# A change to a kernel

A Trainium2 kernel in raw Bass. Each change is traced through the code before it is run; then its result is given, and at the end why.

## The inputs

From the reference program:

~~~python
D_MODEL = 1024
BATCH = 1
SEQ = 512
DEPTH = 2
CTX_LEN = 256
GRID_W = 64
N_POOL_GROUPS = 4
POOL_GROUP = 128
POOL_WIDTH = N_POOL_GROUPS * POOL_GROUP
POOL_WINDOWS = (2, 4, 8, 16)
GLA_HEADS = 4
GLA_DK = 64
GLA_DV = 128
GLA_KW = GLA_HEADS * GLA_DK
GLA_VW = GLA_HEADS * GLA_DV
GATE_RANK = 16
GATE_TAU = 16.0
CHUNK = 64
D_FF = 2816
N_MOD = 9
EPS = 1e-6
OFF_K = 0
OFF_V = OFF_K + GLA_KW
OFF_AF = OFF_V + GLA_VW
OFF_AB = OFF_AF + GATE_RANK
OFF_Q = OFF_AB + GATE_RANK
OFF_R = OFF_Q + GLA_KW
OFF_POOL = OFF_R + GLA_VW
OFF_GP = OFF_POOL + POOL_WIDTH
OFF_GG = OFF_GP + D_MODEL
IN_COLS = OFF_GG + D_MODEL
kernel_name = "hybrid_pool_gla_macaron_dit"
_drawn_inputs = setup_inputs
def setup_inputs(seed: int = 0) -> dict:
    key = jax.random.key(seed)
    ks = jax.random.split(key, 24)
    f32 = jnp.float32
    L = DEPTH
    def nrm(k, shape, fan):
        return jax.random.normal(k, shape, f32) * (fan ** -0.5)
    def near_one(k, shape):
        return 1.0 + 0.02 * jax.random.normal(k, shape, f32)
    def small(k, shape, s):
        return s * jax.random.normal(k, shape, f32)
    return {
        "x": jax.random.normal(ks[0], (BATCH, SEQ, D_MODEL), f32),
        "c": jax.random.normal(ks[1], (BATCH, D_MODEL), f32),
        "ctx": jax.random.normal(ks[2], (BATCH, CTX_LEN, D_MODEL), f32),
        "c_ctx": jax.random.normal(ks[3], (D_MODEL,), f32),
        "w_mod": nrm(ks[4], (L, D_MODEL, N_MOD * D_MODEL), D_MODEL),
        "b_mod": small(ks[5], (L, N_MOD * D_MODEL), 0.02),
        "norm_w": near_one(ks[6], (L, 3, D_MODEL)),
        "ffn1_up": nrm(ks[7], (L, D_MODEL, 2 * D_FF), D_MODEL),
        "ffn1_down": nrm(ks[8], (L, D_FF, D_MODEL), D_FF),
        "w_in": nrm(ks[9], (L, D_MODEL, IN_COLS), D_MODEL),
        "w_af_up": nrm(ks[10], (L, GATE_RANK, GLA_KW), GATE_RANK),
        "b_af": small(ks[11], (L, GLA_KW), 0.1),
        "w_ab_up": nrm(ks[12], (L, GATE_RANK, GLA_KW), GATE_RANK),
        "b_ab": small(ks[13], (L, GLA_KW), 0.1),
        "gla_norm_w": near_one(ks[14], (L, GLA_DV)),
        "pool_w": nrm(ks[15], (L, N_POOL_GROUPS, POOL_GROUP, POOL_GROUP), POOL_GROUP),
        "pool_scale": near_one(ks[16], (L, POOL_WIDTH)),
        "w_br_pool": nrm(ks[17], (L, POOL_WIDTH, D_MODEL), POOL_WIDTH),
        "w_br_gla": nrm(ks[18], (L, GLA_VW, D_MODEL), GLA_VW),
        "w_out": nrm(ks[19], (L, D_MODEL, D_MODEL), D_MODEL),
        "ffn2_up": nrm(ks[20], (L, D_MODEL, 2 * D_FF), D_MODEL),
        "ffn2_down": nrm(ks[21], (L, D_FF, D_MODEL), D_FF),
        "final_norm_w": near_one(ks[22], (D_MODEL,)),
    }
def setup_inputs(seed=0):
    import zlib
    import numpy as np
    out = dict(_drawn_inputs(seed))
    spreads = {}
    factors = {'b_af': 3.124, 'b_ab': 3.597, 'gla_norm_w': 8.0, 'pool_scale': 6.014, 'final_norm_w': 2.82}
    for name, (base, spread) in spreads.items():
        noise = np.random.default_rng([zlib.crc32(name.encode()), seed]).standard_normal(out[name].shape)
        drawn = base * np.exp(spread * noise) if base else spread * noise
        out[name] = __import__('jax').numpy.asarray(drawn.astype(out[name].dtype))
    for name, factor in factors.items():
        out[name] = (out[name] * factor).astype(out[name].dtype)
    return out
~~~

## The kernel

This version passes the check below. Parts that the changes do not touch are left out, as marked.

~~~python
from contextlib import ExitStack
import numpy as np
import concourse.bass as bass
from concourse import mybir
P = 128
D = 1024
SEQ = 512
CTX = 256
NT = SEQ + CTX
DEPTH = 2
GRID_W = 64
GRID_H = SEQ // GRID_W
# ... lines 13 to 39 left out
START_JOBS = 2 * DC // 2
# ... lines 41 to 44 left out
FAST = {(0, 1): 1, (1, 0): 1}
# ... lines 46 to 50 left out
FAST_TERMS = 7
# ... lines 52 to 71 left out
BOTH = ((0, SEQ), (SEQ, CTX))
# ... lines 73 to 76 left out
def make_plan():
    plan, unit, pair, job, fast_pairs = [], 0, 0, START_JOBS, 0
    def add(kind, layer, pairs, ffn=0, third=0, jobs=0, units=None, parts=BOTH, ahead=None, fast=False, lead=0):
        nonlocal unit, pair, job, fast_pairs
        units = 2 * pairs if units is None else units
        plan.append(dict(kind=kind, layer=layer, ffn=ffn, third=third, unit=unit, pair=pair, parts=parts, ahead=ahead,
                         pairs=pairs, units=units, job=job - lead, lead=lead, jobs=jobs, fast=fast, first_fast=fast_pairs))
        unit, pair, job = unit + units, pair + pairs, job + jobs
        fast_pairs += pairs if fast else 0
    def add_ffn(layer, ffn, jobs):
# ... lines 87 to 89 left out
        for t, (_, n) in enumerate(groups):
            add("up", layer, n, ffn, t, jobs[2 * t], parts=parts, lead=2 if t == 0 and (layer, ffn) in ((0, 0), (1, 1)) else 0,
                fast=t >= FAST.get((layer, ffn), len(groups)))
            add("down", layer, DC // 2, ffn, t, jobs[2 * t + 1], parts=parts,
                ahead=BOTH if t == len(groups) - 1 and not end else None)
    for layer in range(DEPTH):
        for ffn in range(2):
            if ffn == 1:
                add("proj", layer, 6, units=17)
                add("gates", layer, 2 * DC, parts=parts_of("gates", layer), jobs=len(GATES_SPOTS[layer]) // 2)
                add("out", layer, DC // 2, parts=parts_of("out", layer),
# ... lines 101 to 145 left out
def build(nc, t):
# ... lines 147 to 241 left out
    slo = lay("slo", [P, 2, DC // 2, P], F32R)
# ... lines 243 to 251 left out
    ssum = lay("ssum", [P, 2, DC // 2, P])
# ... lines 253 to 308 left out
    w_loaded = [sem(f"w_loaded{i}") for i in range(4)]
    hi_split = sem("hi_split")
    lo_split = sem("lo_split")
    w_used = sem("w_used")
# ... lines 313 to 404 left out
    term_sum = sem("term_sum")
    term_hi = sem("term_hi")
    term_lo = sem("term_lo")
    term_done = sem("term_done")
# ... lines 409 to 418 left out
    def repeat(eng, start, end, first, body):
        for i in range(start, min(end, start + first)):
            body(i)
        start += first
# ... lines 423 to 427 left out
    def segments(ph):
        if ph is plan[-1]:
            return [(a, a + 1, False) for a in range(ph["pairs"] // 2)]
        if ph["fast"]:
# ... lines 432 to 478 left out
        before = plan[plan.index(nxt) - 1] if nxt is not plan[0] else nxt
        return before["ahead"] or phase_parts(nxt)
    def tail_slots(ph, s):
        unit = ph["unit"] + DC // 2 + s
# ... lines 483 to 504 left out
        before = sum(p["jobs"] * slabs(p) // 2 for p in plan[:plan.index(ph)])
# ... lines 506 to 511 left out
    def sums_ps(ph):
        n0, n1 = jobs_of(ph)
        nxt = plan[plan.index(ph) + 1]
        return bank(7 if nxt["fast"] and nxt["pair"] % 2 == 0 else 6, SUMS, 4 * (n1 - n0))
# ... lines 516 to 519 left out
    def m_base(l, ffn, third=0):
        return HIDDEN * (2 * l + ffn) + DC * (l + ffn) + sum(n for _, n in groups_of(l, ffn)[:third])
# ... lines 522 to 540 left out
    def fast_next(ph, i, h):
# ... lines 542 to 544 left out
        return nxt if nxt["fast"] else None
# ... lines 546 to 549 left out
    def fast_pairs(ph):
        return range(ph["pairs"] if ph["fast"] else 0)
    def fast_at(ph, j):
        return ph["first_fast"] + j, ph["unit"] + 2 * j, ph["pair"] + j
    def fast_unit(unit):
        return any(ph["unit"] <= unit < ph["unit"] + ph["units"] for ph in plan if ph["fast"])
# ... lines 556 to 561 left out
                    return slice(0, DC), slice(0, 3 * LOW)
        return slice(0, DC), slice(0, P)
    def quarter(unit0, n):
        e = unit0 % 2 if n % 4 < 2 else 1 - unit0 % 2
        return (whi, wlo)[n // 4][:, e, DC // 2 * (n % 2):DC // 2 * (n % 2 + 1)]
    def last_sum(unit0):
        return wsum[:, 1 - unit0 % 2, DC // 2:DC]
    def raw_quarter(unit, part, of=wraw):
        return of[:, unit % 4, DC // 2 * part:DC // 2 * (part + 1)]
    def fast_raw_at(first, unit, r):
        return (raw_quarter(unit, 0), ssum[:, 1], ssum[:, 0], raw_quarter(unit + 1, 0), last_sum(first),
                raw_quarter(unit + 1, 1), raw_quarter(unit, 1))[r]
# ... lines 574 to 579 stand in the diff
        top, bottom = (hhi, hlo, k, k), (hhi, hlo, DC // 2 + k, DC // 2 + k)
        ttop, tbottom = (thi_top, tlo, k, k), (thi_bottom, tlo, k, DC // 2 + k)
        (hi, lo, a, b), t0 = ((top, 0), (ttop, 0), (ttop, HALF), (tbottom, HALF), (bottom, HALF), (tbottom, 0),
                              (bottom, 0))[r]
        return hi[:, a * NT + t0:a * NT + t0 + HALF], lo[:, b * NT + t0:b * NT + t0 + HALF]
    def fast_blocks(top, bottom):
        v, w = top.rearrange("p (k n) -> p k n", n=NT), bottom.rearrange("p (k n) -> p k n", n=NT)
        return w[:, :, HALF:NT], v[:, :, HALF:NT], v[:, :, 0:HALF], w[:, :, 0:HALF]
    def h_part(a, i):
        return h_ready[i % 2], DC * a + i // 2 + 1
    def fill_ps(j, part):
        return bank((3, 5)[j % 2]) if part[0] == 0 else bank(7 if j == FILL - 1 else (4, 2)[j % 2], 0, CTX)
# ... lines 592 to 594 left out
        unit = ph["unit"] + 1
# ... lines 596 to 601 left out
        before = plan[plan.index(ph) - 1] if ph is not plan[0] else ph
# ... lines 603 to 610 left out
    def proj_tensor(pe, l, u0, p0, unit_products, first_pair, inside):
        unit = u0
        for n, units in enumerate(proj_pairs()):
# ... lines 614 to 619 left out
            for s, (what, _, _, _) in enumerate(units):
                outs = [(pt, pair_ps(pair % 2, s, pt)) for pt in parts_of("proj", l, what)]
                mm = unit_products(unit, unit % 2, DC, hhi, hlo, outs, None)
                mm.then_inc(w_used, 1)
# ... lines 624 to 659 left out
    def fill_tensor(pe, l, u0, p0, unit_products):
# ... lines 661 to 666 left out
        for j, (what, _, _, _) in enumerate(fill_units()):
# ... lines 668 to 674 left out
            mm.then_inc(w_used, 1)
# ... lines 676 to 803 left out
    def w_load_count(unit, slot4):
        return 4 * unit + (16 - 4 * slot4)
    def proj_scalar(act, steps, l, u0, p0, split_hi):
        unit = 0
        for n, units in enumerate(proj_pairs()):
            buf = (p0 + n) % 2
            for s, (what, _, _, _) in enumerate(units):
# ... lines 811 to 814 left out
                if what in "ka" and s == len(units) - 1:
                    act.wait_ge(w_used, u0 + unit + 1)
                    act.wait_ge(pair_free, p0 + n)
                    for i, (_, _, m, idx) in enumerate(units):
# ... lines 819 to 842 left out
    def gla_scalar(act, steps, l, u0, p0, split_hi):
# ... lines 844 to 846 left out
        def fill_to(slot):
            nonlocal done
            while done < FILL and SLOTS * (done + 1) + 1 <= slot:
# ... lines 850 to 852 left out
                what, _, _, idx = fill[j]
                act.wait_ge(w_used, u0 + AHEAD + j + 1)
# ... lines 855 to 893 left out
        unit = u0 + AHEAD + 1
# ... lines 895 to 942 left out
    def proj_vector(dve, steps, l, u0, p0, split_lo):
        nc.vector.memset(wup[:], 0.0).then_inc(set_up, 1)
        unit = 0
        for n, units in enumerate(proj_pairs()):
            buf = (p0 + n) % 2
            for s, (what, _, _, idx) in enumerate(units):
# ... lines 949 to 963 left out
                if what in "qv" and s == len(units) - 1:
                    dve.wait_ge(w_used, u0 + unit + 1)
# ... lines 966 to 968 left out
                    for i, (_, _, m, k) in enumerate(units):
# ... lines 970 to 976 left out
                if job == "z":
# ... lines 978 to 980 left out
                    nc.vector.tensor_scalar(z[:, 1, :], ps[:, 3072:3072 + NT], vecs[:, l, row:row + 1], 0.0,
                                            ALU.add, ALU.min).then_inc(misc_free, 1)
# ... lines 983 to 987 left out
                    if d == 0:
                        nc.vector.tensor_tensor_scan(bsum[:, g, :], reset[:], z[:, 1, :], 0.0, ALU.mult,
                                                     ALU.add).then_inc(b_ready, 1)
                    else:
                        steps.link(nc.vector.tensor_tensor_scan(z[:, 2, :], reset[:], z[:, 1, :], 0.0, ALU.mult, ALU.add))
# ... lines 993 to 996 left out
                        nc.vector.tensor_tensor(bsum[:, g, :], z[:, 0, :], z[:, 1, :], ALU.add).then_inc(b_ready, 1)
# ... lines 998 to 1028 left out
    def gla_vector(dve, steps, l, u0, split_lo):
# ... lines 1030 to 1048 left out
        def state_step(pr, s):
# ... lines 1050 to 1053 left out
            for d, order in enumerate((FWD, BWD)):
# ... lines 1055 to 1058 left out
                else:
                    ins = nc.vector.scalar_tensor_tensor(
                        out=states[:, d, nxt, :], in0=states[:, d, ch, :], scalar=dec[:, d, ch:ch + 1],
                        in1=kv, op0=ALU.mult, op1=ALU.add)
            ins.then_inc(kv_used, 1)
        unit = u0 + AHEAD + 1
# ... lines 1065 to 1127 left out
    with ctx:
        block = ctx.enter_context(nc.Block())
        @block.sync
        def _(sp):
# ... lines 1132 to 1144 left out
            def load_mod(ph, job):
                if ph["kind"] == "down" and is_fast(ph):
                    sp.wait_ge(m_ready, m_base(ph["layer"], ph["ffn"], ph["third"] + 1))
                else:
                    at_least(sp, w_used, ph["unit"])
# ... lines 1150 to 1172 left out
            def load_unit(unit, slot, src, k, cols=P):
                if isinstance(unit, int) and fast_unit(unit - 4):
                    sp.wait_ge(w_used, unit - 3)
                else:
                    at_least(sp, lo_split, unit - 3)
                sp.dma_start(wraw[:, slot, 0:k, 0:cols], src).then_inc(w_loaded[slot], 16)
            def load_low(unit, slot, src):
                at_least(sp, lo_split, unit - 3)
                for c in range(3):
                    sp.dma_start(wraw[:, slot, :, c * LOW:(c + 1) * LOW], src
                                 ).then_inc(w_loaded[slot] if c == 2 else low_loaded, 16)
# ... lines 1184 to 1201 left out
            for ph in plan:
# ... lines 1203 to 1210 left out
                if kind == "proj":
                    unit = u0
                    todo = [w for pair in proj_pairs() for w in pair] + fill_units()
                    for what, col, m, _ in todo[:3]:
# ... lines 1215 to 1227 left out
                    for _, col, m, _ in todo[3:]:
# ... lines 1229 to 1234 left out
                for a, b, jobs in segments(ph):
                    def body(i, jobs=jobs):
                        for h in range(2):
# ... lines 1238 to 1251 left out
                            for job, _ in halves_at(ph, i, h, 0, jobs):
                                load_mod(ph, job)
                    repeat(sp, a, b, int(ph is plan[0] and a < 2) or unrolled(ph), body)
                    if ph is plan[-1] and a == 0:
                        sp.wait_ge(w_used, u0)
                        sp.dma_start(w_row[:], t["final_norm_w"].partition_broadcast(P)).then_inc(w_row_loaded, 16)
                for j in fast_pairs(ph):
# ... lines 1259 to 1273 left out
        def _(pe):
# ... lines 1275 to 1297 left out
            def first_pair(unit, buf, parts, a, inside=lambda n_pt, k: None):
                halves = parts is LATENT_HALVES
                def steps_of():
# ... lines 1301 to 1309 left out
                    for n_pt, (t0, _) in enumerate(parts):
# ... lines 1311 to 1314 left out
                for n_pt, k, units in steps_of():
# ... lines 1316 to 1332 left out
                    for s in units:
                        mm = products(s, ((whi, hlo),))
                        if n_pt == len(parts) - 1 and k == DC - 1:
                            mm.then_inc(w_used, 1)
# ... lines 1337 to 1448 left out
            def products_ahead(ph, s, part, kk):
# ... lines 1450 to 1453 left out
                first = part is ph["ahead"][0]
                if first:
# ... lines 1456 to 1463 left out
                if first:
# ... lines 1465 to 1468 left out
                mm.then_inc(ahead_done if first else w_used, 1)
            def fast_tensor(ph):
                unit_at_start = ph["unit"]
                for j in fast_pairs(ph):
                    q, unit, p = fast_at(ph, j)
                    pe.wait_ge(pair_free, p - 1)
                    for r, which in enumerate((0, 1, 2, 3, 2, 3, 0)):
                        out = fast_bank(p, which)
                        if r < FAST_TERMS - 1:
                            pe.wait_ge(term_hi, (FAST_TERMS - 1) * q + r + 1)
# ... lines 1479 to 1492 left out
                        if r < FAST_TERMS - 1:
                            pe.wait_ge(term_lo, (FAST_TERMS - 1) * q + r + 1)
# ... lines 1495 to 1499 left out
                        if r < FAST_TERMS - 1:
                            mm.then_inc(term_done, 1)
                        else:
                            mm.then_inc(w_used, 2)
# ... lines 1504 to 1514 left out
            for n_ph, ph in enumerate(plan):
# ... lines 1516 to 1524 left out
                for a, b, jobs in segments(ph):
                    def body(i, jobs=jobs):
                        for h in range(2):
# ... lines 1528 to 1536 left out
                            for s in range(2):
# ... lines 1538 to 1541 left out
                                first = h == 0 and s == 0
                                if kind == "up":
                                    mm = unit_products(unit, slot, DC, hhi, hlo, outs, None)
                                elif kind == "down":
                                    wait = (m_ready, m_before + 1) if first else None
                                    mm = unit_products(unit, slot, fk, *m_of(ph), outs, wait)
                                elif kind == "out":
                                    wait = (m_ready, m_base_merge(l) + 1) if first else None
# ... lines 1550 to 1559 left out
                                mm.then_inc(w_used, 1)
                                if ph is plan[-1] and s == 0 and i + h:
                                    turn_rows(ph, 2 * i + h - 1)
                                if first and isinstance(i, int) and i == 0 and jobs_pending(ph):
# ... lines 1564 to 1567 left out
                if fast_pairs(ph):
# ... lines 1569 to 1574 left out
        def _(act):
            steps = Steps(act, act_step)
            def split_hi(unit, slot4, slot2, used=None, chunks=DC):
                act.wait_ge(w_loaded[slot4], w_load_count(unit, slot4))
                at_least(act, w_used, unit - 1 if used is None else used)
                k, n = loaded(unit) if chunks == DC else (slice(0, chunks), slice(0, P))
                nc.scalar.activation(whi[:, slot2, k, n], wraw[:, slot4, k, n], ACT.Copy).then_inc(hi_split, 1)
            def split_hi_ahead(ph, s):
                unit = ph["unit"] + DC // 2 + s
                hi, _, slot = tail_slots(ph, s)
                act.wait_ge(w_loaded[unit % 4], w_load_count(unit, unit % 4))
                if s < 2:
                    act.wait_ge(w_used, unit - 1)
                else:
                    act.wait_ge(w_used, ph["unit"])
# ... lines 1590 to 1630 left out
            def hi_chunk(i, a, l, which, parts, tmp):
# ... lines 1632 to 1634 left out
                sh = cond_of(parts[c]) * DEPTH * MODC + l * MODC + 3 * which * DC + j
# ... lines 1636 to 1648 left out
            def t_his(ph, which):
                for n in which:
# ... lines 1651 to 1654 left out
            def fast_hi(ph, j, r):
                q, unit, _ = fast_at(ph, j)
                first = ph["unit"]
                if r in (0, 5, 6):
                    for u in (unit, unit + 1):
                        act.wait_ge(w_loaded[u % 4], w_load_count(u, u % 4))
                else:
                    act.wait_ge(term_sum, 4 * q + (0, 2, 1, 3, 4)[r])
                if j == 0:
                    act.wait_ge(w_used, unit - (1 if r in (0, 1, 4, 5) else 0))
                elif r < FAST_TERMS - 1:
                    act.wait_ge(term_done, (FAST_TERMS - 1) * (q - 1) + r + 1)
                else:
                    act.wait_ge(w_used, unit)
                ins = nc.scalar.activation(quarter(first, r), fast_raw_at(first, unit, r), ACT.Copy)
                if r < FAST_TERMS - 1:
# ... lines 1671 to 1673 left out
            def fast_scalar(ph):
                s0 = m_base(ph["layer"], ph["ffn"], ph["third"]) - DC * (ph["layer"] + ph["ffn"])
                def early_silu(j):
                    q, unit, p = fast_at(ph, j)
                    act.wait_ge(w_used, unit + 2)
                    nc.scalar.activation(stmp_fast[:, 0:HALF], fast_bank(p, 0), ACT.Silu).then_inc(silu_done, 1)
                def m_hi(j):
                    _, _, p = fast_at(ph, j)
                    act.wait_ge(pair_free, p + 1)
                    nc.scalar.activation(mhi_fast[:, j * NT:(j + 1) * NT], mtmp_fast[:, fast_at(ph, j)[0] % 2],
                                         ACT.Copy).then_inc(mhi_done, 1)
                for j in fast_pairs(ph):
                    q, unit, p = fast_at(ph, j)
                    more = j + 1 < ph["pairs"]
# ... lines 1688 to 1691 left out
                    act.wait_ge(term_done, (FAST_TERMS - 1) * q + 1)
                    nc.scalar.activation(u2[:], fast_bank(p, 0), ACT.Copy).then_inc(first_kept, 1)
                    if more:
                        for r in range(4):
                            fast_hi(ph, j + 1, r)
                    else:
                        act.wait_ge(term_done, (FAST_TERMS - 1) * q + 4)
# ... lines 1699 to 1701 left out
                    if more:
# ... lines 1703 to 1715 left out
            def norm_chunk(ph, i):
                nxt, which = following(ph)
                a = 3 * nxt["layer"] + which
                hi_chunk(i, a, nxt["layer"], which, norm_parts(nxt), lambda i: h_row(a, i))
# ... lines 1720 to 1755 left out
            for n_ph, ph in enumerate(plan):
# ... lines 1757 to 1763 left out
                for a, b, jobs in segments(ph):
                    def body(i, jobs=jobs):
                        for h in range(2):
# ... lines 1767 to 1770 left out
                            fast = fast_next(ph, i, h)
                            for s in range(1, 3):
                                if not (isinstance(i, int) and ph is plan[-1] and 2 * i + h == ph["pairs"] - 1 and s == 2) \
                                        and not is_split_ahead(ph, i, h, s) and not is_branch_ahead(ph, i, h, s) \
                                        and not (fast and s == 2):
# ... lines 1776 to 1779 left out
                            if fast:
                                for r in range(FAST_TERMS):
                                    fast_hi(fast, 0, r)
                            if makes_t(ph) and 2 * i + h < 2:
                                t_his(ph, (4 * i + 2 * h, 4 * i + 2 * h + 1))
                            if kind == "up":
                                act.wait_ge(w_used, unit + 2)
# ... lines 1787 to 1793 left out
                            elif kind == "gates" and h == 0:
                                act.wait_ge(w_used, unit + 2)
# ... lines 1796 to 1822 left out
                if fast_pairs(ph):
# ... lines 1824 to 1836 left out
        def _(dve):
# ... lines 1838 to 1847 left out
            def mod_add(ph, job, half):
                n, per = job - START_JOBS, DC // slabs(ph)
                acc, _ = mod_work(ph)
                for k in range(DC // 2 * half, DC // 2 * (half + 1)):
# ... lines 1852 to 1854 left out
                    for c in range(2):
                        if k == 0:
                            ins = nc.vector.tensor_scalar(acc[:, c, :], raw, cond[:, c * DC:c * DC + 1], None, ALU.mult)
                        else:
                            dve.wait_ge(mod_step, MOD_STEPS * n + 2 * k - 1 + c)
                            ins = nc.vector.scalar_tensor_tensor(
                                out=acc[:, c, :], in0=raw, scalar=cond[:, c * DC + k:c * DC + k + 1],
                                in1=acc[:, c, :], op0=ALU.mult, op1=ALU.add)
# ... lines 1863 to 1865 left out
            def mod_reduce(ph, job):
# ... lines 1867 to 1872 left out
                nc.vector.tensor_reduce(red[:].rearrange("p a j n -> p (a j n)")[:, ds(at, JOB_COLS)],
                                        turn.rearrange("p (j n) -> p j n", n=BLK),
                                        mybir.AxisListType.X, ALU.add).then_inc(mod_reduced, 1)
            def mod_finish(ph):
# ... lines 1877 to 1881 left out
                for c in range(2):
                    at = c * DEPTH * MODC + 2 * n0
                    ins = nc.vector.tensor_tensor(
                        modv[:, at:at + 2 * (n1 - n0)].rearrange("p (j h) -> p j h", h=2), sums[:, :, c, :],
                        vecs[:, layer, row:row + 2 * (n1 - n0)].rearrange("p (j h) -> p j h", h=2), ALU.add)
# ... lines 1887 to 1891 left out
            def first_modulation(g):
                dve.wait_ge(mod_sum, START_JOBS // GROUPS * (g + 1))
                halves = lambda v: v.rearrange("p (t j) -> p t j", j=DC)[:, :, 2 * g:2 * g + 2]
                for e in range(2):
                    at = e * DEPTH * MODC
                    ins = nc.vector.tensor_tensor(
                        halves(modv[:, at:at + 2 * DC]),
                        bank(5, 8 * g, 8).rearrange("p (t j c) -> p t j c", t=2, c=2)[:, :, :, e],
                        halves(vecs[:, 0, ROW_BMOD:ROW_BMOD + 2 * DC]), ALU.add)
                ins.then_inc(mod_done, START_JOBS // GROUPS)
                dve.wait_ge(mod_done, START_JOBS // GROUPS * (g + 1))
                for e in range(2):
                    sc = e * DEPTH * MODC + DC + 2 * g
                    steps.link(nc.vector.scalar_tensor_tensor(
                        out=amul[:, e * DC + 2 * g:e * DC + 2 * g + 2], in0=modv[:, sc:sc + 2], scalar=1.0,
                        in1=vecs[:, 0, ROW_NORM + 2 * g:ROW_NORM + 2 * g + 2], op0=ALU.add, op1=ALU.mult))
            def amplitudes(l, which):
                dve.wait_ge(mod_done, mod_needed(l, 3 * which + 2))
                for e in range(2):
                    sc = e * DEPTH * MODC + l * MODC + (3 * which + 1) * DC
                    steps.link(nc.vector.scalar_tensor_tensor(
                        out=amul[:, e * DC:(e + 1) * DC], in0=modv[:, sc:sc + DC], scalar=1.0,
                        in1=vecs[:, l, ROW_NORM + which * DC:ROW_NORM + (which + 1) * DC],
                        op0=ALU.add, op1=ALU.mult))
# ... lines 1916 to 1925 left out
            def rest(i, a, l, which, parts, tmp):
# ... lines 1927 to 1929 left out
                sh = cond_of(parts[e]) * DEPTH * MODC + l * MODC + 3 * which * DC + j
                nc.vector.scalar_tensor_tensor(
                    out=hlo[:, j * NT + t0:j * NT + t0 + m], in0=tmp(i)[:, t0:t0 + m],
                    scalar=modv[:, sh:sh + 1], in1=hhi[:, j * NT + t0:j * NT + t0 + m].bitcast(F32),
                    op0=ALU.add, op1=ALU.subtract).then_inc(h_ready[0], 1)
            def norm_step(i, a, l, which, parts, tmp, factor):
                if i < DC * len(parts):
                    scaled(i, a, parts, tmp, factor)
                if i % 2:
                    rest(i - 1, a, l, which, parts, tmp)
            def norm_chunk(ph, i):
                nxt, which = following(ph)
                a = 3 * nxt["layer"] + which
                norm_step(i, a, nxt["layer"], which, norm_parts(nxt), lambda i: h_row(a, i), ps[:, 3072:3072 + NT])
# ... lines 1944 to 1962 left out
            def update_ahead(ph, s, half):
                part = t0, m = ph["ahead"][half]
                n, p = DC // 2 + s, ph["pair"] + 2 + s // 2
                if half:
                    dve.wait_ge(w_used, ph["unit"] + n + 1)
# ... lines 1968 to 1970 left out
                nc.vector.scalar_tensor_tensor(
                    out=x[:, n * NT + t0:n * NT + t0 + m], in0=bank(3 * (p % 2) + s % 2, 0, m),
                    scalar=gate[:, e * DC + n:e * DC + n + 1], in1=x[:, n * NT + t0:n * NT + t0 + m],
                    op0=ALU.mult, op1=ALU.add).then_inc(pair_free if half and s % 2 else ahead_x, 1)
            def add_last_square(ph):
# ... lines 1976 to 1978 left out
                nc.vector.tensor_tensor(ssq[:, t0:t0 + c], ssq[:, t0:t0 + c], sq[:, 1, t0:t0 + c],
                                        ALU.add).then_inc(sq_used, 1)
            def tail(ph):
                nxt, which = following(ph)
# ... lines 1983 to 1988 left out
                amplitudes(nxt["layer"], which)
# ... lines 1990 to 2011 left out
            def t_sums(ph, which):
                f0 = fast_ffn(ph) - 1
                dve.wait_ge(raw_shifted, DC * (f0 + 1))
                dve.wait_ge(h_ready[1], DC * (3 * ph["layer"] + 2 * ph["ffn"] + 1))
                s22, s12, s11, s21 = fast_blocks(hraw[:, 0:DC // 2 * NT], hraw[:, DC // 2 * NT:])
                for n in which:
                    out, x0, x1, op = ((s22, s12, s22, ALU.subtract), (s12, s11, s12, ALU.subtract),
                                       (s11, s22, s11, ALU.subtract), (s21, s11, s21, ALU.add))[n]
                    nc.vector.tensor_tensor(out, x0, x1, op).then_inc(t_summed, 1)
                    dve.wait_ge(t_summed, 4 * f0 + n + 1)
            def t_los(ph, which):
                for n in which:
                    dve.wait_ge(t_hi, 4 * (fast_ffn(ph) - 1) + n + 1)
                    nc.vector.tensor_tensor(
# ... lines 2026 to 2049 stand in the diff
                first = ph["unit"]
                if r < FAST_TERMS - 1:
# ... lines 2052 to 2058 stand in the diff
                    ins.then_inc(term_lo, 1)
                else:
                    ins.then_inc(lo_split, 2)
            def fast_vector(ph):
                s0 = m_base(ph["layer"], ph["ffn"], ph["third"]) - DC * (ph["layer"] + ph["ffn"])
                m0 = m_base(ph["layer"], ph["ffn"], ph["third"])
                def m_early(j):
                    q = fast_at(ph, j)[0]
                    dve.wait_ge(silu_done, s0 + j + 1)
                    dve.wait_ge(early_b, q + 1)
                    m = mtmp_fast[:, q % 2, 0:HALF]
                    nc.vector.tensor_tensor(m, m, stmp_fast[:, 0:HALF], ALU.mult).then_inc(pair_free, 1)
                def m_lo(j):
                    q = fast_at(ph, j)[0]
# ... lines 2073 to 2076 left out
                for j in fast_pairs(ph):
                    q, unit, p = fast_at(ph, j)
                    done = (FAST_TERMS - 1) * q
                    more = j + 1 < ph["pairs"]
                    early, late = mtmp_fast[:, q % 2, 0:HALF], mtmp_fast[:, q % 2, HALF:NT]
                    if j == 0:
                        fast_lo_term(ph, j, 2)
                        fast_lo_term(ph, j, 3)
                    else:
                        m_early(j - 1)
                        fast_lo_term(ph, j, 4)
                        m_lo(j - 1)
                    dve.wait_ge(term_done, done + 2)
                    dve.wait_ge(first_kept, q + 1)
                    steps.link(nc.vector.tensor_tensor(u2[:], fast_bank(p, 1), u2[:], ALU.add))
                    if j == 0 and jobs_pending(ph):
                        mod_finish(jobs_pending(ph))
                    fast_lo_term(ph, j, 5 if j else 4)
# ... lines 2095 to 2113 stand in the diff
                    dve.wait_ge(late_silu, q + 1)
                    dve.wait_ge(seventh_read, q + 1)
                    nc.vector.tensor_tensor(late, late, stmp_fast[:, HALF:NT], ALU.mult).then_inc(late_m, 1)
                    if more:
                        fast_lo_term(ph, j + 1, 2)
                        fast_lo_term(ph, j + 1, 3)
                    else:
                        split_lo(unit + 2, (unit + 2) % 4, unit % 2)
                m_early(ph["pairs"] - 1)
                m_lo(ph["pairs"] - 1)
            dve.memset(ones[:], 1.0)
            dve.memset(condp[:], 0.0).then_inc(condp_zero, 1)
            dve.memset(eps[:], EPS).then_inc(set_up, 1)
            dve.wait_ge(s_ident, 16)
            steps.link(nc.vector.tensor_tensor(fold[:], ident[:, 0:BLK], ident[:, BLK:2 * BLK], ALU.add))
            for q in (2, 3):
                steps.link(nc.vector.tensor_tensor(fold[:], fold[:], ident[:, BLK * q:BLK * (q + 1)], ALU.add))
            def copy_x(b):
                dve.wait_ge(xt_ready, b + 1)
# ... lines 2133 to 2155 left out
            for n_ph, ph in enumerate(plan):
# ... lines 2157 to 2172 left out
                    make_gates()
                m0 = m_base(l, ph["ffn"], ph["third"])
                s0 = m0 - DC * (l + ph["ffn"])
                for a, b, jobs in segments(ph):
                    def body(i, jobs=jobs):
                        for h in range(2):
                            pair, buf = p0 + 2 * i + h, (p0 + h) % 2
                            unit = u0 + 4 * i + 2 * h
                            if kind == "gates" and h == 0 and isinstance(i, int) and i == 0:
                                gates_ahead_vector(dve, l, buf, lambda: split_lo(unit + 2, (u0 + 2) % 4, u0 % 2, chunks=4))
                            fast = fast_next(ph, i, h)
                            if not is_split_ahead(ph, i, h, 1):
# ... lines 2185 to 2193 stand in the diff
                            if not (isinstance(i, int) and ph is plan[-1] and 2 * i + h == ph["pairs"] - 1) \
                                    and not is_branch_ahead(ph, i, h, 2) and not fast:
                                split_lo(unit + 2, (u0 + 2 * h + 2) % 4, u0 % 2,
                                         chunks=DC if kind != "gates" or h else 4)
                            if h == 0 and isinstance(i, int) and i == 0 and jobs_pending(ph):
                                mod_finish(jobs_pending(ph))
                                if needs_gates:
                                    make_gates()
                            for job, half in halves_at(ph, i, h, 1, jobs):
                                mod_add(ph, job, half)
                            if makes_t(ph):
                                if 2 * i + h < 2:
# ... lines 2206 to 2220 left out
                            elif kind in ("down", "out"):
                                if ph is plan[-1] and 2 * i + h:
                                    weigh_rows(2 * i + h - 1)
                                if ph is not plan[-1]:
                                    dve.wait_ge(w_used, unit + 2)
                                for s in range(2):
                                    n = 4 * i + 2 * h + s
                                    if ph is plan[-1]:
                                        dve.wait_ge(w_used, unit + s + 1)
                                    for t0, m in parts:
                                        e = cond_of((t0, m))
                                        ins = nc.vector.scalar_tensor_tensor(
                                            out=x[:, ds(n * NT + t0, m)], in0=pair_ps(buf, s, (t0, m)),
                                            scalar=gate[:, ds(e * DC + n, 1)], in1=x[:, ds(n * NT + t0, m)],
                                            op0=ALU.mult, op1=ALU.add)
# ... lines 2236 to 2240 left out
                            else:
                                dve.wait_ge(w_used, unit + 2)
# ... lines 2243 to 2249 left out
                                nc.vector.tensor_tensor(mf[:, 1, ds(i * NT, c)], mf[:, 0, ds(i * NT, c)],
                                                        mf[:, 1, ds(i * NT, c)], ALU.add).then_inc(merge_ready, 1)
# ... lines 2252 to 2256 left out
                if fast_pairs(ph):
# ... lines 2258 to 2263 left out
            nc.vector.tensor_reduce(rstd, tok[:, 0:4 * XBLK].rearrange("p (b q) -> p b q", q=4),
                                    mybir.AxisListType.X, ALU.add).then_inc(out_sum, 1)
# ... lines 2266 to 2273 left out
        def _(pool):
            steps = Steps(pool, pool_step)
            def add_squares(j, parts, squares, used):
# ... lines 2277 to 2279 left out
                nc.gpsimd.tensor_tensor(ssq[:, t0:t0 + c], ssq[:, t0:t0 + c], sq[:, j % 2, t0:t0 + c],
                                        ALU.add).then_inc(sq_used, 1)
# ... lines 2282 to 2290 left out
            def windows(n, w, rows):
# ... lines 2292 to 2294 left out
                while k < w:
                    m = n + w - 2 * k
                    steps.link(nc.gpsimd.tensor_tensor(view(1 - i, 0, m), view(i, 0, m), view(i, k, k + m), ALU.add))
# ... lines 2298 to 2304 left out
            def pool_groups(l, p0):
                pool.wait_ge(s_mix, MIX * (l + 1))
                pool.wait_ge(misc_ready, MISC * l + 8)
                for g, w in enumerate(WINDOWS):
                    pool.wait_ge(fill_free, (FILL - 1) * l + g + 1)
                    src = u[:, g, :]
                    if w // 2 >= GRID_H:
                        rows, n = 1, SEQ // 2
                        steps.link(nc.gpsimd.tensor_tensor(racc[:, 0:n], src[:, 0:n], src[:, n:2 * n], ALU.add))
                        while n > GRID_W:
                            n //= 2
                            steps.link(nc.gpsimd.tensor_tensor(racc[:, 0:n], racc[:, 0:n], racc[:, n:2 * n], ALU.add))
                    else:
                        rows = GRID_H
                        steps.link(nc.gpsimd.tensor_copy(racc[:, 0:GRID_W], src[:, 0:GRID_W]))
                        steps.link(nc.gpsimd.tensor_tensor(racc[:, GRID_W:], src[:, GRID_W:SEQ],
                                                           src[:, 0:SEQ - GRID_W], ALU.add))
                        for o in range(-(w // 2), w // 2):
                            if o not in (-1, 0):
                                a, b = max(0, -o) * GRID_W, (GRID_H - max(0, o)) * GRID_W
                                steps.link(nc.gpsimd.tensor_tensor(racc[:, a:b], racc[:, a:b],
                                                                   src[:, a + o * GRID_W:b + o * GRID_W], ALU.add))
# ... lines 2327 to 2339 left out
                        inner = pad_edges(CTX, w, 1)
                        steps.link(nc.gpsimd.tensor_copy(inner, src[:, None, SEQ:NT]))
                        sums, free = windows(CTX, w, 1)
                        half = GRID_W // 2
                        for a, b, rec in ((0, half, recs[:, g, None, GRID_H:GRID_H + half]),
                                          (CTX - half, CTX, recs[:, g, None, GRID_H + half:]),
                                          (half, CTX - half, recs[:, g, None, GRID_H + half - 1:GRID_H + half]
                                           .to_broadcast([P, 1, CTX - 2 * half]))):
                            steps.link(nc.gpsimd.tensor_tensor(free[:, :, a:b], sums[:, :, a:b], rec, ALU.mult))
                        ins = nc.gpsimd.tensor_tensor(src[:, None, SEQ:NT], free, src[:, None, SEQ:NT], ALU.subtract)
                    ins.then_inc(pooled, 1)
                    pool.wait_ge(pooled, 4 * l + g + 1)
# ... lines 2352 to 2359 stand in the diff
                    steps.link(nc.gpsimd.memset(att[:], 0.0))
                    pool.wait_ge(b_ready, 4 * (l + 1))
                    steps.link(nc.gpsimd.memset(qbd[DK:P, :, 0, :], 0.0))
                    nc.gpsimd.memset(qbd[0:DK, :, 1, :], 0.0).then_inc(qbd_zero, 1)
                    pool.wait_ge(qbd_zero, l + 1)
                    steps.link(nc.gpsimd.memset(kpad[CHUNK:P, :, :, 0, :], 0.0))
                    nc.gpsimd.memset(kpad[0:CHUNK, :, :, 1, :], 0.0).then_inc(kpad_zero, 1)
                    pool.wait_ge(kpad_zero, l + 1)
                    pool_groups(l, p0)
                    c = blocks(l) * P
                    for h in range(HEADS):
                        pool.wait_ge(o_used, o_before(l, h // 2) + blocks(l))
# ... lines 2372 to 2378 left out
                elif last_norm_out(ph) and ph is not plan[-1]:
                    pool.wait_ge(w_used, u0 + 2)
# ... lines 2381 to 2383 left out
                    if ph["ahead"]:
                        nxt, which = following(ph)
                        a = 3 * nxt["layer"] + which
# ... lines 2387 to 2428 left out
~~~

## The check

Each version is built for the chip and then run in the instruction-level simulator with its race detector on. The run must end, and the outputs must be finite and agree with the reference within bounds. A version can fail by a data race, a semaphore race, a deadlock, NaN or inf, wrong values, a read of memory that it has not written, or a refusal by the build. The simulator fills memory that was never written with NaN and refuses most reads of bytes that still belong to an earlier tile. The race detector takes semaphore waits and drains, with what follows from them, as order. Queue order serves between TensorE's matmuls and transposes, except in the row-tile case below; on another engine it does not order a compute instruction's write after an earlier compute instruction's read, whatever the distance. It also counts as data races, when nothing orders them, two engines on one PSUM bank and 32-partition quadrant, reads included; two matmuls from different row tiles of one tiling mode into one bank and quadrant; and two Pool instructions in which different Q7 cores both read or both write the same 16 partitions, the cores being counted from each operand's start partition. A wait on an engine's compute instruction covers its earlier compute instructions. Most reads of SBUF or PSUM bytes last written under another tensor's name are refused, padding included.

## Change 1, to the kernel above

~~~diff
--- before.py
+++ after.py
@@ -574,6 +574,12 @@
     def fast_lo_at(first, unit, r):
         return (raw_quarter(unit, 0, wrest), slo[:, 1], slo[:, 0], raw_quarter(unit + 1, 0, wrest), quarter(first, 7),
                 raw_quarter(unit + 1, 1, wrest), raw_quarter(unit, 1, wrest))[r]
+    def sum_operands(first, unit, n):
+        top = raw_quarter(unit, 0), raw_quarter(unit, 1)
+        bottom = raw_quarter(unit + 1, 0), raw_quarter(unit + 1, 1)
+        s1, s2 = ssum[:, 0], ssum[:, 1]
+        return ((s1, bottom[0], bottom[1]), (s2, s1, top[0]), (bottom[0], top[0], bottom[0]),
+                (last_sum(first), s2, top[1]))[n]
     def fast_bank(p, which):
         return bank(((0, 1, 2, 6), (3, 4, 5, 7))[p % 2][which], 0, HALF)
     def fast_moving(r, k):
@@ -2026,24 +2032,16 @@
                         fast_blocks(tlo[:, 0:DC // 2 * NT], tlo[:, DC // 2 * NT:])[n],
                         fast_blocks(hraw[:, 0:DC // 2 * NT], hraw[:, DC // 2 * NT:])[n],
                         fast_blocks(thi_top[:], thi_bottom[:])[n].bitcast(F32), ALU.subtract).then_inc(t_lo, 1)
-            def fast_sums(ph, j, which):
-                q, unit, _ = fast_at(ph, j)
-                first = ph["unit"]
-                top = raw_quarter(unit, 0), raw_quarter(unit, 1)
-                bottom = raw_quarter(unit + 1, 0), raw_quarter(unit + 1, 1)
-                s1, s2 = ssum[:, 0], ssum[:, 1]
+            def fast_sums(ph, which):
+                q, unit, _ = fast_at(ph, 0)
                 for n in which:
                     if n == 0:
                         for u in (unit, unit + 1):
                             dve.wait_ge(w_loaded[u % 4], w_load_count(u, u % 4))
-                    if j == 0:
-                        dve.wait_ge(w_used, unit - (0 if n == 3 else 2))
-                    else:
-                        dve.wait_ge(term_done, (FAST_TERMS - 1) * (q - 1) + (3, 3, 3, 5)[n])
+                    dve.wait_ge(w_used, unit - (0 if n == 3 else 2))
                     if n:
                         dve.wait_ge(term_sum, 4 * q + n)
-                    out, x0, x1 = ((s1, bottom[0], bottom[1]), (s2, s1, top[0]), (bottom[0], top[0], bottom[0]),
-                                   (last_sum(first), s2, top[1]))[n]
+                    out, x0, x1 = sum_operands(ph["unit"], unit, n)
                     nc.vector.tensor_tensor(out, x0, x1, ALU.add).then_inc(term_sum, 1)
             def fast_lo_term(ph, j, r):
                 q, unit, _ = fast_at(ph, j)
@@ -2052,7 +2050,7 @@
                     dve.wait_ge(term_hi, (FAST_TERMS - 1) * q + r + 1)
                 else:
                     dve.wait_ge(hi_split, unit + 2)
-                dve.wait_ge(term_sum, 4 * q + (3 if r == 0 else 4))
+                dve.wait_ge(term_sum, 4 * q + (3, 2, 1, 3, 4, 4, 4)[r])
                 ins = nc.vector.tensor_tensor(fast_lo_at(first, unit, r), fast_raw_at(first, unit, r),
                                               quarter(first, r).bitcast(F32), ALU.subtract)
                 if r < FAST_TERMS - 1:
@@ -2095,19 +2093,15 @@
                     dve.wait_ge(term_done, done + 3)
                     nc.vector.tensor_tensor(late, fast_bank(p, 2), u2[:], ALU.add).then_inc(fifth_read, 1)
                     fast_lo_term(ph, j, 6 if j else 5)
-                    if more:
-                        fast_sums(ph, j + 1, range(3))
                     dve.wait_ge(term_done, done + 4)
                     dve.wait_ge(fifth_read, q + 1)
                     nc.vector.tensor_tensor(late, fast_bank(p, 3), late, ALU.subtract).then_inc(seventh_read, 1)
                     if j == 0:
                         fast_lo_term(ph, j, 6)
-                    if more:
-                        fast_lo_term(ph, j + 1, 0)
                     dve.wait_ge(term_done, done + 5)
                     nc.vector.tensor_tensor(stmp_fast[:, HALF:NT], fast_bank(p, 2), u2[:], ALU.add).then_inc(late_a, 1)
                     if more:
-                        fast_sums(ph, j + 1, (3,))
+                        fast_lo_term(ph, j + 1, 0)
                         fast_lo_term(ph, j + 1, 1)
                     dve.wait_ge(term_done, done + 6)
                     nc.vector.tensor_tensor(early, fast_bank(p, 3), u2[:], ALU.subtract).then_inc(early_b, 1)
@@ -2185,9 +2179,9 @@
                                 split_lo(unit + 1, (u0 + 2 * h + 1) % 4, (u0 + 1) % 2,
                                          chunks=4 if kind == "gates" and h else DC)
                             if fast:
-                                fast_sums(fast, 0, range(3))
+                                fast_sums(fast, range(3))
                                 fast_lo_term(fast, 0, 0)
-                                fast_sums(fast, 0, (3,))
+                                fast_sums(fast, (3,))
                                 fast_lo_term(fast, 0, 1)
                             for job, half in halves_at(ph, i, h, 0, jobs):
                                 mod_add(ph, job, half)
@@ -2352,8 +2346,19 @@
             def clear_squares(n):
                 at_least(pool, var_ready, n)
                 steps.link(nc.gpsimd.memset(ssq[:], 0.0))
+            def fast_sums(ph):
+                for j in fast_pairs(ph)[1:]:
+                    q, unit, _ = fast_at(ph, j)
+                    for u in (unit, unit + 1):
+                        pool.wait_ge(w_loaded[u % 4], w_load_count(u, u % 4))
+                    for n in range(4):
+                        pool.wait_ge(term_done, (FAST_TERMS - 1) * (q - 1) + (3, 3, 3, 5)[n])
+                        pool.wait_ge(term_sum, 4 * q + n)
+                        out, x0, x1 = sum_operands(ph["unit"], unit, n)
+                        nc.gpsimd.tensor_tensor(out, x0, x1, ALU.add).then_inc(term_sum, 1)
             odd_chunks(0, BOTH)
             for ph in plan:
+                fast_sums(ph)
                 l, kind, u0, p0 = ph["layer"], ph["kind"], ph["unit"], ph["pair"]
                 if kind == "proj":
                     pool.wait_ge(misc_ready, MISC * l + 4)
~~~

### Trace

**Step 1. The hunks.**
- Hunk 1 adds `sum_operands`: the (out, x0, x1) table over `wraw` quarters, `ssum[:, 0]`, `ssum[:, 1]` and `last_sum(first)`.
- Hunk 2 cuts the VectorE `fast_sums` to pair j = 0 and drops its `term_done` waits.
- Hunk 3 changes the `term_sum` wait in `fast_lo_term` from `3 if r == 0 else 4` to `(3, 2, 1, 3, 4, 4, 4)[r]`.
- Hunk 4 removes both `fast_sums(ph, j + 1, ...)` calls from `fast_vector` and moves `fast_lo_term(ph, j + 1, 0)` behind `late_a`.
- Hunk 5 adapts the two call sites for j = 0.
- Hunk 6 adds a GpSimd `fast_sums` for j ≥ 1, with waits on `w_loaded`, `term_done` and `term_sum`.

**Step 2. Operands and counts.** Below, u = `unit`, top0/top1 are the halves of slot u % 4, bot0/bot1 those of slot (u + 1) % 4.

| n | out | reads |
|---|---|---|
| 0 | s1 | bot0, bot1 |
| 1 | s2 | s1, top0 |
| 2 | bot0 | top0, bot0 |
| 3 | `last_sum` | s2, top1 |

The table equals the removed one. All operands are slices along free dimensions of `wraw`, `ssum` and `wsum`, none a PSUM bank, so GpSimd may take them. `term_sum` still gains 4 per pair: VectorE for j = 0, Pool after that. Sum n waits for `4 * q + n`, so each increment follows the one before, across both engines, and a count names exactly one sum. Per pair the TensorE gives `term_done` 6 increments, for r = 0..5.

**Step 3. Does `fast_lo_term` still wait for its raw operand?** By `fast_raw_at`: r = 0 reads top0, r = 1 reads s2 (needs 4q + 2), r = 2 reads s1 (4q + 1), r = 3 reads bot0 (4q + 3), r = 4 reads `last_sum` (4q + 4). The new tuple gives 2, 1, 3, 4 for these. Read after write is covered.

**Step 4. Do the low terms overwrite what the sums still read?** `fast_lo_at` writes `raw_quarter(unit, 0, wrest)` for r = 0, `slo[:, 1]` for r = 1 and `slo[:, 0]` for r = 2. The `lay` addresses and `wrest` are left out. The old wait `3 if r == 0` matches sum 2, the last reader of top0, which fits `wrest` lying over `wraw` in place. The same pattern would put `slo[:, 1]`, of shape [P, 2, DC // 2, P], over s2. Sum 3 reads s2, and r = 1 now waits only for 4q + 2. So the question is whether anything else places lo term 1 after sum 3.

For j = 0, the text order on VectorE is `fast_sums(fast, (3,))` then `fast_lo_term(fast, 0, 1)`. The check states that queue order off TensorE does not order a write after an earlier read. The remaining wait is `term_hi` ≥ 6q + 2, the ScalarE copy `fast_hi(fast, 0, 1)`. That copy waits `term_sum, 4 * q + (0, 2, 1, 3, 4)[1]` = 4q + 2 and `w_used`; the copy before it, r = 0, waits `w_loaded` and `w_used`. Neither follows sum 3. The old wait for 4q + 4 was the only printed line that ordered these two instructions, and hunk 3 removes it.

**Step 5. Is there printed evidence that `slo` and `ssum` share bytes?** The writes to s1 and s2 carried the waits `term_done ... + (3, 3, 3, 5)[n]`. Sum 0 of pair q writes s1 only. Its earlier engine readers under the name `ssum` are `fast_hi` r = 2 and lo term 2 of pair q − 1; the latter sat earlier on the same VectorE queue. `term_done` at 6(q − 1) + 3 means the TensorE has finished term r = 2, which waited `term_lo` ≥ 6(q − 1) + 3 and reads `slo[:, 0]`. That wait would serve either way, since it also proves lo term 2 has read s1. It does not prove the overlay. The name `slo` as F32R with the shape of `ssum`, and the old blanket 4 for r = 1, point to an in-place write: had `slo` been separate, r = 1 would have needed only 2, while r = 0 was tuned down to exactly 3. The author distinguished r = 0 from the rest, and 4 is the exact count of the last reader of s2. The declaration arguments print no address, so the overlay is inferred, not read.

**Step 6. Lo term 1 for j ≥ 1.** Take q = 1 in the first fast phase (`first_fast` = 0). Pool sum 3 waits `term_done` ≥ 5 and `term_sum` ≥ 7, then reads s2. VectorE in trip j = 0 waits `term_done` ≥ 5, writes `late_a`, runs lo term 0 (`term_sum` ≥ 7), then lo term 1 (`term_hi` ≥ 8, `term_sum` ≥ 6). `term_hi` 8 comes from `fast_hi(ph, 1, 1)`, waiting `term_sum` ≥ 6 and `term_done` ≥ 2. No wait reaches `term_sum` 8, so both instructions become ready at nearly the same moment on different engines. With the overlay this is a write against an unordered read on every later pair, up to the last.

**Step 7. Lo terms 2 and 3.** Lo term 2 writes `slo[:, 0]`; the last sum reading s1 is sum 1 (4q + 2), and lo term 0 has already waited 4q + 3 on the same queue. Lo term 3 writes over bot0 after sum 2 through its wait for 3. Lo terms 5 and 6 (bot1, top1) keep 4, which covers sum 3's read of top1.

**Step 8. Pool writes against earlier readers.** For q = 1, sums 0 and 1 wait `term_done` ≥ 3: terms 1 and 2 of pair 0 are done, and they waited `term_hi` and `term_lo` up to 3, so the readers of s2 and s1 are finished. Sum 3 writes `last_sum` after `term_done` ≥ 5, term 4, which waited for its hi and lo. bot0 is fresh after `w_loaded`. The reload of these slots waits `w_used, unit - 3`, which for u + 4 is u + 1 and follows term 6; lo term 6 waits 4q + 4, but whether term 6 waits on `lo_split` stands in lines left out.

**Step 9. A cycle of waits?** Pool sums of pair q need the loads and `term_done` up to 6(q − 1) + 5, which depend on lo terms 0..4 of pair q − 1, issued earlier on VectorE without needing pair q. Lo term (j + 1, 0) now comes after `late_a` and needs sum 2 and `term_hi`; ScalarE issues `fast_hi(ph, j + 1, 0..3)` after `first_kept`, needing only sums 0..2. Term 5 of pair q needs lo term 5, issued before. `fast_sums(ph)` heads the Pool's work for the phase; other Pool duties are partly left out, and the printed ones show no dependence back onto them.

**Step 10. Weighing.** Counts, engines and read-after-write orders hold, and no cycle appears. The one order lost is sum 3's read of s2 against lo term 1's write of `slo[:, 1]`, met first at j = 0 on VectorE in the last pair before the first fast phase, and again on every Pool pair. It is a fault on every schedule if `slo` overlays `ssum`, which the old wait values suggest but the printed lines do not state. If the two are separate, the version passes. The forecast is a data race.

Verdict before the run: it fails with a data race (chance of passing: 33 in 100).

### Result

The version failed with a data race.

~~~text
RaceCondition: Single-core race (core 0)
WRITE(slo) without proper synchronization with prior op READ(ssum) which is Pool instruction #149, but this WRITE is only synchronized with Pool instructions through #148.
Prior Instruction I-28083 :  PL TensorTensor wait:S[term_sum]>=7 out=[dt.float32@wsum_set+512:[[2048, 128], [1, 512]]] in=[dt.float32@ssum_set+512:[[1024, 128], [1, 512]], dt.float32@wraw_set+3584:[[4096, 128], [1, 512]]] op=AluOpType.add  update:S[term_sum]++1
Current Instruction I-24191 : DVE TensorTensor wait:S[term_sum]>=6 out=[dt.float32r@slo_set+512:[[1024, 128], [1, 512]]] in=[dt.float32@ssum_set+512:[[1024, 128], [1, 512]], dt.float32@whi_set+1536:[[2048, 128], [1, 512]]] op=AluOpType.subtract  update:S[term_lo]++1
~~~

## Trying a fix

Step 6 found this fault. The Pool read is sum 3 of pair q = 1, with `term_sum` >= 7; the VectorE write to `slo` is lo term 1, whose 4 * 1 + 2 gives the printed 6. Hunk 3's entry 2 must be 4, so that the write waits for 8, sum 3's increment.

~~~diff
--- before.py
+++ after.py
@@ -2051,5 +2051,5 @@
                 else:
                     dve.wait_ge(hi_split, unit + 2)
-                dve.wait_ge(term_sum, 4 * q + (3, 2, 1, 3, 4, 4, 4)[r])
+                dve.wait_ge(term_sum, 4 * q + (3, 4, 1, 3, 4, 4, 4)[r])
                 ins = nc.vector.tensor_tensor(fast_lo_at(first, unit, r), fast_raw_at(first, unit, r),
                                               quarter(first, r).bitcast(F32), ALU.subtract)
~~~

Count 4q + 4 orders lo term 1 after the last reader of `ssum[:, 1]`. Lo term 2 may keep 1, since lo term 0 has waited for 4q + 3 on the same engine, past the last sum that reads `ssum[:, 0]`. The longer wait should not deadlock: Pool's sum 3 needs `term_done` only up to done + 5, already reached at that point. What remains is the Pool queue's left-out work or a second race that this one hid. Chance of passing: 82 in 100.

The patched version passed the check.

The run confirms that count 8 orders lo term 1 of pair 1 after sum 3, and that no second fault lay behind this one in the simulator; the patched version was not run on a chip. The patch cures the fault. It gives up lo term 1's start beside sum 3, while the sums stay on Pool. The lowered counts of lo terms 2 and 3 stay in the code but no longer decide anything, since lo term 1 waits for 4q + 4 ahead of them on VectorE.

## Why change 1 failed

An in-place write must follow every earlier reader of those bytes, not only their producer. The message shows that `slo` and `ssum` share bytes, something the printed `lay` lines do not state. Before the change, `3 if r == 0 else 4` protected this write.

A chip is exposed too (not run). The Trainium skill, "Trainium Architecture — The Big Picture", says engines synchronize only through semaphores, so sum 3 could add the residue in place of `s2`.

The trace in hindsight. Step 6 decided it; its counts 7, 6 and 8 hold. It rested on the overlay, which steps 4 and 5 inferred from the old wait values and the shape because the addresses are left out, and which the message confirms.

Step 10 is not borne out in "met first at j = 0 on VectorE": the report is at q = 1, Pool against VectorE. The j = 0 case of step 4 went unreported and no printed line explains why; the patched version waits for 4q + 4 there too.

Step 5 is false in "Its earlier engine readers under the name `ssum` are `fast_hi` r = 2 and lo term 2": sum 1 also reads `s1`, three readers in all.

Step 2 is false in "Sum n waits for `4 * q + n`" for sum 0 on VectorE, where `if n:` skips the wait; the order still holds, since the last lo terms of the pair before have waited for 4q on that queue.

Steps 8 and 9 also leaned on left-out lines.

To carry over. When a change lowers a semaphore count to what an instruction's inputs need, check whether its output overlays a buffer under another name. If it does, the count must still reach the last reader of those bytes, unless another wait or a drain already orders the write after that reader, as lo term 0's wait does for lo term 2.
